# A change to a kernel

A Trainium2 kernel in Tile. Each change is traced through the code before it is run; then its result is given, and at the end why.

## The reference

~~~python
import math
import jax, jax.numpy as jnp
from jax import lax
import numpy as np
D_MODEL = 1024
BATCH = 1
SEQ = 512
DEPTH = 2
CHUNK = 64
EPS = 1e-6
NEG_INF = -1e30
N_BRANCH = 3
BR_WIDTH = 512
SGU_BLOCK = 128
SGU_GROUPS = 8
SGU_GROUP_DIM = BR_WIDTH // SGU_GROUPS
MLA_HEADS = 8
MLA_NOPE = 64
MLA_ROPE = 32
MLA_V = 64
MLA_QK = MLA_NOPE + MLA_ROPE
MLA_Q_RANK = 256
MLA_KV_RANK = 128
ROPE_BASE = 10000.0
Q_BLOCK = 128
CA_HEADS = 8
CA_HEAD_DIM = BR_WIDTH // CA_HEADS
LEFT_CHUNKS = 8
BAND = (LEFT_CHUNKS + 1) * CHUNK
REL_CLIP = 128
IN_WIDTHS = (BR_WIDTH, BR_WIDTH, BR_WIDTH,
             MLA_Q_RANK, MLA_KV_RANK, MLA_ROPE, BR_WIDTH,
             BR_WIDTH, BR_WIDTH, BR_WIDTH, BR_WIDTH,
             N_BRANCH * D_MODEL)
D_IN = sum(IN_WIDTHS)
kernel_name = "hybrid_sgu_mla_chunkattn_streaming"
def rmsnorm(x, g):
    xf = x.astype(jnp.float32)
    y = xf * lax.rsqrt(jnp.mean(xf * xf, axis=-1, keepdims=True) + EPS)
    return (y * g.astype(jnp.float32)).astype(x.dtype)
def layernorm(x, g, b):
    xf = x.astype(jnp.float32)
    mu = jnp.mean(xf, axis=-1, keepdims=True)
    xc = xf - mu
    y = xc * lax.rsqrt(jnp.mean(xc * xc, axis=-1, keepdims=True) + EPS)
    return (y * g.astype(jnp.float32) + b.astype(jnp.float32)).astype(x.dtype)
def apply_rope(x, pos):
    half = x.shape[-1] // 2
    inv = ROPE_BASE ** (-jnp.arange(half, dtype=jnp.float32) / half)
    ang = pos.astype(jnp.float32)[:, None] * inv[None, :]
    cos = jnp.cos(ang)[:, None, :]
    sin = jnp.sin(ang)[:, None, :]
    xf = x.astype(jnp.float32)
    x1, x2 = xf[..., :half], xf[..., half:]
    return jnp.concatenate([x1 * cos - x2 * sin, x1 * sin + x2 * cos], axis=-1).astype(x.dtype)
def sgu_mixer(u, v, ln_g, ln_b, w_s, b_s):
    B, S, _ = u.shape
    nb = S // SGU_BLOCK
    v = layernorm(v, ln_g, ln_b)
    vb = v.reshape(B, nb, SGU_BLOCK, SGU_GROUPS, SGU_GROUP_DIM)
    tri = jnp.tril(jnp.ones((SGU_BLOCK, SGU_BLOCK), dtype=bool))
    ws = jnp.where(tri[None], w_s, 0.0).astype(v.dtype)
    mixed = jnp.einsum('gts,bnsgc->bntgc', ws, vb) + b_s.T.astype(v.dtype)[None, None, :, :, None]
    return u * mixed.reshape(B, S, BR_WIDTH)
def mla_mixer(q_down, kv_down, k_rope_in, q_norm_g, kv_norm_g, w_uq, w_ukv, pos):
    B, S, _ = q_down.shape
    cq = rmsnorm(q_down, q_norm_g)
    q = (cq @ w_uq).reshape(B, S, MLA_HEADS, MLA_QK)
    q = jnp.concatenate([q[..., :MLA_NOPE], apply_rope(q[..., MLA_NOPE:], pos)], axis=-1)
    ckv = rmsnorm(kv_down, kv_norm_g)
    kv = (ckv @ w_ukv).reshape(B, S, MLA_HEADS, MLA_NOPE + MLA_V)
    k_nope, v = kv[..., :MLA_NOPE], kv[..., MLA_NOPE:]
    k_r = apply_rope(k_rope_in[:, :, None, :], pos)
    k = jnp.concatenate([k_nope, jnp.broadcast_to(k_r, (B, S, MLA_HEADS, MLA_ROPE))], axis=-1)
    scale = MLA_QK ** -0.5
    nqb = S // Q_BLOCK
    qb = q.reshape(B, nqb, Q_BLOCK, MLA_HEADS, MLA_QK).transpose(1, 0, 2, 3, 4)
    key_chunk = jnp.arange(S) // CHUNK
    def block(args):
        qi, bi = args
        s = jnp.einsum('bqhd,bkhd->bhqk', qi, k).astype(jnp.float32) * scale
        q_chunk = (bi * Q_BLOCK + jnp.arange(Q_BLOCK)) // CHUNK
        mask = key_chunk[None, :] <= q_chunk[:, None]
        s = jnp.where(mask[None, None], s, NEG_INF)
        p = jax.nn.softmax(s, axis=-1).astype(v.dtype)
        return jnp.einsum('bhqk,bkhd->bqhd', p, v)
    o = lax.map(block, (qb, jnp.arange(nqb)))
    return o.transpose(1, 0, 2, 3, 4).reshape(B, S, MLA_HEADS * MLA_V)
def chunk_band_mixer(q, k, v, rel_table):
    B, S, _ = q.shape
    nc = S // CHUNK
    pad = LEFT_CHUNKS * CHUNK
    q = q.reshape(B, S, CA_HEADS, CA_HEAD_DIM)
    k = k.reshape(B, S, CA_HEADS, CA_HEAD_DIM)
    v = v.reshape(B, S, CA_HEADS, CA_HEAD_DIM)
    kp = jnp.pad(k, ((0, 0), (pad, 0), (0, 0), (0, 0)))
    vp = jnp.pad(v, ((0, 0), (pad, 0), (0, 0), (0, 0)))
    qc = q.reshape(B, nc, CHUNK, CA_HEADS, CA_HEAD_DIM).transpose(1, 0, 2, 3, 4)
    i = jnp.arange(CHUNK)
    j = jnp.arange(BAND)
    dist = i[:, None] + pad - j[None, :]
    idx = jnp.clip(dist, -REL_CLIP, REL_CLIP) + REL_CLIP
    bias = rel_table[:, idx].astype(jnp.float32)
    scale = CA_HEAD_DIM ** -0.5
    def chunk(args):
        qi, ci = args
        kb = lax.dynamic_slice_in_dim(kp, ci * CHUNK, BAND, axis=1)
        vb = lax.dynamic_slice_in_dim(vp, ci * CHUNK, BAND, axis=1)
        s = jnp.einsum('bqhd,bkhd->bhqk', qi, kb).astype(jnp.float32) * scale + bias[None]
        valid = j >= (LEFT_CHUNKS - ci) * CHUNK
        s = jnp.where(valid[None, None, None, :], s, NEG_INF)
        p = jax.nn.softmax(s, axis=-1).astype(vb.dtype)
        return jnp.einsum('bhqk,bkhd->bqhd', p, vb)
    o = lax.map(chunk, (qc, jnp.arange(nc)))
    return o.transpose(1, 0, 2, 3, 4).reshape(B, S, BR_WIDTH)
def setup_inputs(seed: int = 0) -> dict:
    key = jax.random.key(seed)
    ks = jax.random.split(key, 16)
    f32 = jnp.float32
    L, D = DEPTH, D_MODEL
    nrm = lambda k, shape, s: jax.random.normal(k, shape, f32) * s
    return {
        "x": jax.random.normal(ks[0], (BATCH, SEQ, D), f32),
        "w_in": nrm(ks[1], (L, D, D_IN), D ** -0.5),
        "pre_g": 1.0 + nrm(ks[2], (L, D), 0.1),
        "post_g": 1.0 + nrm(ks[3], (L, D), 0.1),
        "sgu_ln_g": 1.0 + nrm(ks[4], (L, BR_WIDTH), 0.1),
        "sgu_ln_b": nrm(ks[5], (L, BR_WIDTH), 0.02),
        "sgu_w": nrm(ks[6], (L, SGU_GROUPS, SGU_BLOCK, SGU_BLOCK), SGU_BLOCK ** -0.5),
        "sgu_b": 1.0 + nrm(ks[7], (L, SGU_GROUPS, SGU_BLOCK), 0.1),
        "mla_q_norm_g": 1.0 + nrm(ks[8], (L, MLA_Q_RANK), 0.1),
        "mla_kv_norm_g": 1.0 + nrm(ks[9], (L, MLA_KV_RANK), 0.1),
        "mla_w_uq": nrm(ks[10], (L, MLA_Q_RANK, MLA_HEADS * MLA_QK), MLA_Q_RANK ** -0.5),
        "mla_w_ukv": nrm(ks[11], (L, MLA_KV_RANK, MLA_HEADS * (MLA_NOPE + MLA_V)), MLA_KV_RANK ** -0.5),
        "ca_rel_bias": nrm(ks[12], (L, CA_HEADS, 2 * REL_CLIP + 1), 0.5),
        "w_branch": nrm(ks[13], (L, N_BRANCH, BR_WIDTH, D), BR_WIDTH ** -0.5),
        "gate_b": nrm(ks[14], (L, N_BRANCH, D), 0.1),
        "w_out": nrm(ks[15], (L, D, D), D ** -0.5),
    }
def reference(x, w_in, pre_g, post_g, sgu_ln_g, sgu_ln_b, sgu_w, sgu_b,
              mla_q_norm_g, mla_kv_norm_g, mla_w_uq, mla_w_ukv, ca_rel_bias,
              w_branch, gate_b, w_out):
    B, S, D = x.shape
    pos = jnp.arange(S)
    offsets = [0]
    for w in IN_WIDTHS:
        offsets.append(offsets[-1] + w)
    for l in range(DEPTH):
        xn = rmsnorm(x, pre_g[l])
        proj = xn @ w_in[l]
        (u_a, v_a, z_a, qd_b, kvd_b, kr_b, z_b,
         q_c, k_c, v_c, z_c, g_logits) = [proj[..., offsets[n]:offsets[n + 1]] for n in range(len(IN_WIDTHS))]
        y_a = sgu_mixer(u_a, v_a, sgu_ln_g[l], sgu_ln_b[l], sgu_w[l], sgu_b[l]) * jax.nn.silu(z_a)
        y_b = mla_mixer(qd_b, kvd_b, kr_b, mla_q_norm_g[l], mla_kv_norm_g[l],
                        mla_w_uq[l], mla_w_ukv[l], pos) * jax.nn.silu(z_b)
        y_c = chunk_band_mixer(q_c, k_c, v_c, ca_rel_bias[l]) * jax.nn.silu(z_c)
        ys = jnp.stack([y_a, y_b, y_c], axis=2)
        br = jnp.einsum('bsnc,ncd->bsnd', ys, w_branch[l])
        gates = jax.nn.sigmoid(g_logits.reshape(B, S, N_BRANCH, D) + gate_b[l])
        merged = jnp.sum(gates * br, axis=2)
        x = x + rmsnorm(merged @ w_out[l], post_g[l])
    return x
_drawn_inputs = setup_inputs
def setup_inputs(seed=0):
    import zlib
    import numpy as np
    out = dict(_drawn_inputs(seed))
    spreads = {}
    factors = {'sgu_ln_b': 4.672, 'mla_q_norm_g': 4.733, 'mla_kv_norm_g': 2.946}
    for name, (base, spread) in spreads.items():
        noise = np.random.default_rng([zlib.crc32(name.encode()), seed]).standard_normal(out[name].shape)
        drawn = base * np.exp(spread * noise) if base else spread * noise
        out[name] = __import__('jax').numpy.asarray(drawn.astype(out[name].dtype))
    for name, factor in factors.items():
        out[name] = (out[name] * factor).astype(out[name].dtype)
    return out
~~~

## The kernel

This version passes the check below.

~~~python
from contextlib import ExitStack
import concourse.bass as bass
import concourse.tile as tile
from concourse import bass_utils, mybir
from concourse.masks import make_identity
from concourse._compat import with_exitstack
F32 = mybir.dt.float32
F32R = mybir.dt.float32r
AF = mybir.ActivationFunctionType
ALU = mybir.AluOpType
AX = mybir.AxisListType
PSUM = bass.MemoryType.PSUM
P = 128
L = 2
D = 1024
S = 512
KT = D // P
TB = S // P
BW = 512
BT = BW // P
H = 8
QK = 96
NOPE = 64
ROPE = 32
HALF = ROPE // 2
EPS = 1e-6
NEG = -1e30
PTS = 384
LAG = 2
RATES = ((26, 3.55), (31, 3.6), (35, 4.5), (39, 5.2), (99, 4.1))
def f32(ap):
    return ap.bitcast(F32)
@with_exitstack
def trunk_kernel(ctx, tc, x, wtm, wqd, wrv, wqk, wfm, wgate, wbr, wout,
                 cols, post_g, ln_g, ln_b, sgu_wt, rel, csnd, out):
    nc = tc.nc
    v_, s_, g_, t_ = nc.vector, nc.scalar, nc.gpsimd, nc.tensor
    cst = ctx.enter_context(tc.tile_pool(name="cst", bufs=1))
    wp = ctx.enter_context(tc.tile_pool(name="wp", bufs=4))
    wk = ctx.enter_context(tc.tile_pool(name="wk", bufs=1))
    sm = ctx.enter_context(tc.tile_pool(name="sm", bufs=4))
    psm = ctx.enter_context(tc.tile_pool(name="psm", bufs=3, space=PSUM))
    pss = ctx.enter_context(tc.tile_pool(name="pss", bufs=2, space=PSUM))
    pst = ctx.enter_context(tc.tile_pool(name="pst", bufs=2, space=PSUM))
    pso = ctx.enter_context(tc.tile_pool(name="pso", bufs=1, space=PSUM))
    dr = ctx.enter_context(tc.tile_pool(name="dr", bufs=1, space=bass.MemoryType.DRAM))
    ident = cst.tile([P, P], F32, name="ident")
    make_identity(nc, ident)
    mhalf = cst.tile([P, 1], F32, name="mhalf")
    g_.memset(mhalf, -0.5)
    A_h = cst.tile([P, KT, S], F32R, name="A_h")
    A_l = cst.tile([P, KT, S], F32R, name="A_l")
    mrg = cst.tile([P, KT, S], F32, name="mrg")
    YT = cst.tile([P, TB, BW], F32, name="YT")
    X = cst.tile([P, 2 * BT, S], F32R, name="X")
    QR = mrg[:, 5:7, :].rearrange("p a (c d) -> p (a c) d", d=256)
    krp = YT[:, :, 384:384 + ROPE]
    csn = YT[:, :, 416:448]
    cos, sin = csn[:, :, 0:HALF], csn[:, :, HALF:ROPE]
    vt = cst.tile([P, TB, 2 * BW], F32R, name="vt")
    PT_h = cst.tile([P, TB * PTS + P], F32R, name="PT_h")
    PT_l = cst.tile([P, TB * PTS + P], F32R, name="PT_l")
    x1 = dr.tile([S, D], F32, name="x1")
    ZB = 3 * PTS + 2 * P
    g_.memset(PT_h[:, ZB:ZB + P].bitcast(F32), 0.0)
    g_.memset(PT_l[:, ZB:ZB + P].bitcast(F32), 0.0)
    cnt = [0]
    def split_w(src_ap, cols, pool=True):
        return split_raw(load_raw(src_ap, cols), cols, pool)
    def load_raw(src_ap, cols):
        raw = wp.tile([P, 1024], F32, name="wraw", tag="wraw", bufs=4)
        nc.sync.dma_start(out=raw[:, :cols], in_=src_ap)
        return raw
    def after(ins, first):
        tc.add_manual_dep(ins.ins, first.ins.name,
                          mybir.DependencyInfo(mybir.DependencyClass.NoSync, mybir.DependencyReason.DATA),
                          reason="order in the queue")
    def split_raw(raw, cols, pool, first=None):
        hi = wp.tile([P, 1024], F32R, name="whi", tag="whi", bufs=4)
        lo = wp.tile([P, 1024], F32R, name="wlo", tag="wlo", bufs=4)
        s_.copy(out=hi[:, :cols], in_=raw[:, :cols])
        e = v_
        if pool:
            cnt[0] += 1
            e = g_ if cnt[0] % 2 == 0 else v_
        i = e.tensor_tensor(out=lo[:, :cols], in0=raw[:, :cols], in1=f32(hi[:, :cols]), op=ALU.subtract)
        if first is not None:
            after(i, first)
        return hi, lo
    def mm3(ps, lh, ll, rh, rl, start, stop):
        t_.matmul(out=ps, lhsT=lh, rhs=rh, start=start, stop=False)
        t_.matmul(out=ps, lhsT=lh, rhs=rl, start=False, stop=False)
        t_.matmul(out=ps, lhsT=ll, rhs=rh, start=False, stop=stop)
    def main():
        return psm.tile([P, S], F32, name="pm", tag="pm")
    def tpsum():
        return pst.tile([P, S], F32, name="pt", tag="pt")
    def small(tag, n, bufs=4):
        return sm.tile([P, n], F32, name=tag, tag=tag, bufs=bufs)
    def rstd_of(ssum, n):
        r = small("rs", 2)
        g_.tensor_scalar(out=r[:, 1:2], in0=ssum, scalar1=1.0 / n, scalar2=EPS, op0=ALU.mult, op1=ALU.add)
        g_.tensor_tensor(out=r[:, 0:1], in0=r[:, 1:2], in1=mhalf[:, 0:1], op=ALU.pow)
        return r
    def rstd_rows(ss):
        r = small("rs", 2)
        v_.scalar_tensor_tensor(out=r[:, 1:2], in0=ss[:, 0:1], scalar=EPS, in1=ss[:, 1:2], op0=ALU.add, op1=ALU.add)
        g_.tensor_tensor(out=r[:, 0:1], in0=r[:, 1:2], in1=mhalf[:, 0:1], op=ALU.pow)
        return r
    def x_rows(tb):
        return mrg[:, 2 * tb:2 * tb + 2, :]
    def qtile(nm):
        return wk.tile([P, S], F32R, name=nm, tag="qk", bufs=10)
    def bk_t(n):
        return wk.tile([P, n], F32, name="bk", tag="bk", bufs=2)
    def tmp_t():
        return wk.tile([P, S], F32, name="tmp", tag="tmp", bufs=3)
    def p_t(qb):
        return wk.tile([P, (qb + 1) * P], F32, name=f"pp{qb}", tag=f"pp{qb}", bufs=1)
    def norm_x(tb, c):
        xr = x_rows(tb)
        ss = small("ss", 2)
        j = tmp_t()
        for hf in range(2):
            s_.activation(out=j, in_=xr[:, hf, :], func=AF.Square, scale=D ** -0.5, accum_out=ss[:, hf:hf + 1])
        r = rstd_rows(ss)
        for hf in range(2):
            xs = tmp_t()
            i = v_.tensor_scalar(out=xs, in0=xr[:, hf, :], scalar1=r[:, 0:1], scalar2=None, op0=ALU.mult)
            pt = tpsum()
            for k in range(4):
                t_.transpose(pt[:, k * P:(k + 1) * P], xs[:, k * P:(k + 1) * P], ident)
            for k in range(4):
                d = hf * 4 + k
                sl = (slice(None), d, slice(tb * P, (tb + 1) * P))
                pg = c["pre"][:, d:d + 1]
                s_.activation(out=A_h[sl], in_=pt[:, k * P:(k + 1) * P], func=AF.Copy, scale=pg)
                v_.scalar_tensor_tensor(out=A_l[sl], in0=pt[:, k * P:(k + 1) * P], scalar=pg,
                                        in1=f32(A_h[sl]), op0=ALU.mult, op1=ALU.subtract)
        return i
    def load_consts(l):
        t = cst.tile([P, 4 * KT + H + 3], F32, name=f"col_{l}")
        nc.sync.dma_start(out=t, in_=cols[l])
        c = {"pre": t[:, 0:KT], "gb": t[:, KT:4 * KT], "sb": t[:, 4 * KT:4 * KT + H], "mg": t[:, 4 * KT + H:]}
        c["gbh"] = cst.tile([P, 3 * KT], F32, name=f"gbh_{l}")
        g_.tensor_scalar(out=c["gbh"], in0=c["gb"], scalar1=0.5, scalar2=None, op0=ALU.mult)
        return c
    def tm_unit(pieces, n, tb, c0=0, c1=None):
        c1 = n if c1 is None else c1
        ps = main()
        tbs = slice(tb * P, (tb + 1) * P)
        for j, (hi, lo) in enumerate(pieces):
            for kk in range(2):
                kt = 2 * j + kk
                cs = slice(kk * n + c0, kk * n + c1)
                mm3(ps[:, :c1 - c0], A_h[:, kt, tbs], A_l[:, kt, tbs], hi[:, cs], lo[:, cs], kt == 0, kt == KT - 1)
        return ps
    def fm_unit(src, done):
        hi, lo = split_w(src, 1024)
        ps = main()
        for kt in range(KT):
            mm3(ps, hi[:, kt * P:(kt + 1) * P], lo[:, kt * P:(kt + 1) * P],
                A_h[:, kt, :], A_l[:, kt, :], kt == 0, kt == KT - 1)
            if kt == KT // 2 - 1:
                yield 2.56
        done(ps)
        yield 2.56
    def split_ps(hi, lo, ps, scale=None):
        if scale is None:
            s_.copy(out=hi, in_=ps)
            v_.tensor_tensor(out=lo, in0=ps, in1=f32(hi), op=ALU.subtract)
        else:
            s_.activation(out=hi, in_=ps, func=AF.Copy, scale=scale)
            v_.scalar_tensor_tensor(out=lo, in0=ps, scalar=scale, in1=f32(hi), op0=ALU.mult, op1=ALU.subtract)
    def silu2(ps, long):
        th = tmp_t()
        s_.activation(out=th, in_=ps, func=AF.Tanh, scale=0.5)
        zs = wk.tile([P, S], F32, name="zs", tag="zs", bufs=2) if long else th
        v_.scalar_tensor_tensor(out=zs, in0=th, scalar=1.0, in1=ps, op0=ALU.add, op1=ALU.mult)
        return zs
    def yb_pair():
        return (wk.tile([P, S], F32R, name="ybh", tag="ybh", bufs=4),
                wk.tile([P, S], F32R, name="ybl", tag="ybl", bufs=4))
    def x_pair(k):
        return X[:, k, :], X[:, BT + k, :]
    def gate_units(l, c, i, ys, last):
        for m in range(KT):
            ths = []
            def tanh(ps):
                th = tmp_t()
                s_.activation(out=th, in_=ps, func=AF.Tanh, scale=0.5,
                              bias=c["gbh"][:, i * KT + m:i * KT + m + 1])
                ths.append(th)
            yield from fm_unit(wgate[l, i * KT + m], tanh)
            th = ths[0]
            bh, bl = split_w(wbr[l, i, m], BW)
            pb = main()
            for kt in range(BT):
                mm3(pb, bh[:, kt * P:(kt + 1) * P], bl[:, kt * P:(kt + 1) * P],
                    ys[kt][0], ys[kt][1], kt == 0, kt == BT - 1)
            if i == 0:
                v_.scalar_tensor_tensor(out=mrg[:, m, :], in0=th, scalar=1.0, in1=pb, op0=ALU.add, op1=ALU.mult)
            else:
                v_.scalar_tensor_tensor(out=th, in0=th, scalar=1.0, in1=pb, op0=ALU.add, op1=ALU.mult)
                e = v_ if last else g_
                e.tensor_tensor(out=mrg[:, m, :], in0=mrg[:, m, :], in1=th, op=ALU.add)
            yield 2.56
    def sgu_v(l):
        lng = wk.tile([P, S], F32, name="lng", tag="zs", bufs=2)
        lnb = wk.tile([P, S], F32, name="lnb", tag="zs", bufs=2)
        nc.sync.dma_start(out=lng, in_=ln_g[l:l + 1, :].broadcast_to([P, BW]))
        nc.sync.dma_start(out=lnb, in_=ln_b[l:l + 1, :].broadcast_to([P, BW]))
        pv = [split_w(wtm[l, 0, j], 1024, False) for j in range(4)]
        for tb in range(TB):
            ps = tm_unit(pv, BW, tb)
            st = small("bn", 10, 2)
            mv, r = st[:, 6:8], st[:, 9:10]
            v_.bn_stats(out=st[:, 0:6], in_=ps)
            v_.bn_aggr(out=mv, in_=st[:, 0:6])
            g_.tensor_scalar(out=st[:, 8:9], in0=mv[:, 1:2], scalar1=EPS, scalar2=None, op0=ALU.add)
            g_.tensor_tensor(out=r, in0=st[:, 8:9], in1=mhalf[:, 0:1], op=ALU.pow)
            vn = tmp_t()
            v_.scalar_tensor_tensor(out=vn, in0=ps, scalar=mv[:, 0:1], in1=lng, op0=ALU.subtract, op1=ALU.mult)
            v_.scalar_tensor_tensor(out=vn, in0=vn, scalar=r, in1=lnb, op0=ALU.mult, op1=ALU.add)
            hi, lo = x_pair(tb)
            s_.copy(out=hi, in_=vn)
            v_.tensor_tensor(out=lo, in0=vn, in1=f32(hi), op=ALU.subtract)
            yield 5.1
    def sgu_w(l):
        raw = wp.tile([P, 1024], F32, name="wraw", tag="wraw", bufs=4)
        nc.sync.dma_start(out=raw, in_=sgu_wt[l])
        g_.affine_select(out=raw.rearrange("p (g t) -> p g t", g=H), in_=raw.rearrange("p (g t) -> p g t", g=H),
                         pattern=[[0, H], [1, P]], compare_op=ALU.is_ge, fill=0.0, base=0, channel_multiplier=-1)
        wh, wl = PT_h[:, 0:1024], PT_l[:, 0:1024]
        s_.copy(out=wh, in_=raw)
        v_.tensor_tensor(out=wl, in0=raw, in1=f32(wh), op=ALU.subtract)
    def sgu_mix(l, c):
        wh, wl = PT_h[:, 0:1024], PT_l[:, 0:1024]
        for g in range(H):
            gs = slice(g * P, (g + 1) * P)
            cs = slice(g * 64, (g + 1) * 64)
            ps = pss.tile([P, S], F32, name="ps_s", tag="ps_s")
            po = ps[:, 0:TB * 64].rearrange("p (b c) -> p b c", b=TB)
            mm3(po, wh[:, gs], wl[:, gs], X[:, 0:BT, cs], X[:, BT:2 * BT, cs], True, True)
            s_.activation(out=mrg[:, 0:TB, cs], in_=po, func=AF.Identity, bias=c["sb"][:, g:g + 1])
            if g % 4 == 3:
                yield 1.3
    def sgu_u(l):
        pu = [split_w(wtm[l, 1, j], 1024, False) for j in range(4)]
        for tb in range(TB):
            ps = tm_unit(pu, BW, tb)
            v_.tensor_tensor(out=mrg[:, tb, :], in0=ps, in1=mrg[:, tb, :], op=ALU.mult)
            yield 5.1
    def sgu_z(l):
        pz = [split_w(wtm[l, 2, j], 1024, False) for j in range(4)]
        for tb in range(TB):
            ps = tm_unit(pz, BW, tb)
            zs = silu2(ps, False)
            v_.tensor_tensor(out=mrg[:, tb, :], in0=mrg[:, tb, :], in1=zs, op=ALU.mult)
            yield 5.1
    def sgu_y(ys):
        for k in range(BT):
            pt = tpsum()
            for tb in range(TB):
                t_.transpose(pt[:, tb * P:(tb + 1) * P], mrg[:, tb, k * P:(k + 1) * P], ident)
            y = x_pair(k)
            split_ps(y[0], y[1], pt)
            ys.append(y)
            yield 0.3
    def ca_qk(l, kind, p, qk):
        a, b = qtile("qa"), qtile("qb")
        kl = qtile("kl") if kind else None
        qk[(kind, p)] = (a, b, kl)
        lo, hi = slice(0, 64), slice(64, 128)
        def done(ps):
            if kind == 0:
                for t, r, o in ((a, lo, hi), (b, hi, lo)):
                    s_.activation(out=t[r], in_=ps[r], func=AF.Copy, scale=0.125)
                    v_.scalar_tensor_tensor(out=t[o], in0=ps[r], scalar=0.125, in1=f32(t[r]),
                                            op0=ALU.mult, op1=ALU.subtract)
            else:
                for t, r, o in ((a, lo, hi), (b, hi, lo)):
                    s_.copy(out=t[r], in_=ps[r])
                    v_.tensor_tensor(out=kl[r], in0=ps[r], in1=f32(t[r]), op=ALU.subtract)
                    s_.copy(out=t[o], in_=ps[r])
        yield from fm_unit(wfm[l, kind * 4 + p], done)
    def z_unit(l, kind, p, zd):
        def done(ps):
            zd[p] = silu2(ps, True)
        yield from fm_unit(wfm[l, kind * 4 + p], done)
    def norm_p(pp, n, se, rc):
        v_.reciprocal(out=rc, in_=se)
        v_.tensor_scalar(out=pp[:, :n], in0=pp[:, :n], scalar1=rc, scalar2=None, op0=ALU.mult)
    def turn_p(pp, qb):
        n = (qb + 1) * P
        pt = tpsum()
        for kb in range(qb + 1):
            t_.transpose(pt[:, kb * P:(kb + 1) * P], pp[:, kb * P:(kb + 1) * P], ident)
        src = pt[:, :n].rearrange("p (k q) -> p k q", k=qb + 1)
        def dst(T):
            b = T[:, qb * P:(qb + 1) * P]
            return bass.AP(b.tensor, b.offset, [list(b.ap[0]), [PTS, qb + 1], [1, P]])
        s_.copy(out=dst(PT_h), in_=src)
        v_.tensor_tensor(out=dst(PT_l), in0=src, in1=f32(dst(PT_h)), op=ALU.subtract)
    def av(h):
        po = pso.tile([P, S], F32, name="po", tag="po")
        for kb in range(TB):
            q0 = min(kb, 2) * P
            n = S - q0
            o = kb * PTS + q0
            lv = vt[:, kb, h * P:(h + 1) * P]
            t_.matmul(out=po[:, q0:], lhsT=lv, rhs=PT_h[:, o:o + n], start=kb == 0, stop=False)
            t_.matmul(out=po[:, q0:], lhsT=lv, rhs=PT_l[:, o:o + n], start=False, stop=kb == TB - 1)
        return po
    def add_halves(po, yo, j):
        tt = tmp_t()
        s_.copy(out=tt[0:64], in_=po[64:128])
        v_.tensor_tensor(out=yo[64 * j:64 * j + 64], in0=po[0:64], in1=tt[0:64], op=ALU.add)
    def finish_y(yo, zs, y, e):
        e.tensor_tensor(out=yo, in0=yo, in1=zs, op=ALU.mult)
        s_.copy(out=y[0], in_=yo)
        v_.tensor_tensor(out=y[1], in0=yo, in1=f32(y[0]), op=ALU.subtract)
        return y
    def split_v(tb, hs, ps_v, nh):
        dv = vt[:, tb, hs * P:(hs + nh) * P].rearrange("p (h s c) -> p h s c", s=2, c=64)
        s_.copy(out=dv[:, :, 0, :], in_=ps_v)
        v_.tensor_tensor(out=dv[:, :, 1, :], in0=ps_v, in1=f32(dv[:, :, 0, :]), op=ALU.subtract)
    def ca_v(l):
        pc = [split_w(wtm[l, 3, j], 1024, False) for j in range(4)]
        for tb in range(TB):
            ps = tm_unit(pc, BW, tb)
            split_v(tb, 0, ps.rearrange("p (h c) -> p h c", c=64), H)
            yield 5.1
    def ca_bias(l, h):
        bias = bk_t(S)
        nc.sync.dma_start(out=bias, in_=rel[l, h])
        g_.memset(bias[0:64, S - 64:S], NEG)
        return bias
    def ca_p(h, qb, q, k, bias):
        j = h % 2
        bs = slice(j * 64, j * 64 + 64)
        qs = slice(qb * P, (qb + 1) * P)
        n = (qb + 1) * P
        nn = max(n, 256)
        ps = pss.tile([P, S], F32, name="ps_s", tag="ps_s")
        t_.matmul(out=ps[:, :nn], lhsT=q[j][:, qs], rhs=k[j][:, :nn], start=True, stop=False)
        t_.matmul(out=ps[:, :nn], lhsT=q[j][bs, qs], rhs=k[2][bs, :nn], start=False, stop=True)
        pp = p_t(qb)
        st = small("st", 4)
        mx, nm, se = st[:, 0:1], st[:, 1:2], st[:, 2:3]
        v_.tensor_tensor_reduce(out=pp[:, :n], in0=ps[:, :n], in1=bias[:, S - n:S], scale=1.0, scalar=-3e38,
                                op0=ALU.add, op1=ALU.max, accum_out=mx)
        v_.tensor_scalar(out=nm, in0=mx, scalar1=-1.0, scalar2=None, op0=ALU.mult)
        s_.activation(out=pp[:, :n], in_=pp[:, :n], func=AF.Exp, bias=nm, accum_out=se)
        norm_p(pp, n, st[:, 2:3], st[:, 3:4])
        return pp
    def mla_p(h, qb, t, r, krs):
        a, b, kl = t
        bs = slice((h % 2) * 64, (h % 2) * 64 + 64)
        qs = slice(qb * P, (qb + 1) * P)
        n = (qb + 1) * P
        nn = max(n, 256)
        ps = pss.tile([P, S], F32, name="ps_s", tag="ps_s")
        t_.matmul(out=ps[:, :nn], lhsT=a[:, qs], rhs=b[:, :nn], start=True, stop=False)
        t_.matmul(out=ps[:, :nn], lhsT=a[bs, qs], rhs=kl[bs, :nn], start=False, stop=False)
        t_.matmul(out=ps[:, :nn], lhsT=r[0:QK, qs], rhs=krs[0:QK, :nn], start=False, stop=True)
        v_.memset(ps[0:64, n - 64:n], NEG)
        st = small("st", 4)
        nm, se = st[:, 1:2], st[:, 2:3]
        v_.tensor_reduce(out=nm, in_=ps[:, :n], axis=AX.X, op=ALU.max, negate=True)
        pp = p_t(qb)
        s_.activation(out=pp[:, :n], in_=ps[:, :n], func=AF.Exp, bias=nm, accum_out=se)
        norm_p(pp, n, st[:, 2:3], st[:, 3:4])
        return pp
    def rope(e, x1_, x2_, cs, sn, view):
        ts = [tmp_t(), tmp_t()]
        tv = [view(ts[i // 2][:, (i % 2) * 256:(i % 2) * 256 + 256]) for i in range(4)]
        e.tensor_tensor(out=tv[0], in0=x1_, in1=cs, op=ALU.mult)
        e.tensor_tensor(out=tv[1], in0=x2_, in1=sn, op=ALU.mult)
        e.tensor_tensor(out=tv[2], in0=x1_, in1=sn, op=ALU.mult)
        e.tensor_tensor(out=tv[3], in0=x2_, in1=cs, op=ALU.mult)
        e.tensor_tensor(out=x1_, in0=tv[0], in1=tv[1], op=ALU.subtract)
        e.tensor_tensor(out=x2_, in0=tv[2], in1=tv[3], op=ALU.add)
    def mla_down(l, st, raws, first=None):
        pc = [split_raw(raws[j], 832, False, first) if j < len(raws) else split_w(wqd[l, j], 832, False) for j in range(4)]
        for tb in range(TB):
            ps = tm_unit(pc, 416, tb)
            ss = small("ss", 2)
            j = tmp_t()
            s_.activation(out=j[:, 0:256], in_=ps[:, 0:256], func=AF.Square, accum_out=ss[:, 0:1])
            s_.activation(out=j[:, 256:384], in_=ps[:, 256:384], func=AF.Square, accum_out=ss[:, 1:2])
            s_.copy(out=krp[:, tb, :], in_=ps[:, 384:416])
            rq = rstd_of(ss[:, 0:1], 256)
            rk = rstd_of(ss[:, 1:2], 128)
            v_.tensor_scalar(out=YT[:, tb, 0:256], in0=ps[:, 0:256], scalar1=rq[:, 0:1], scalar2=None, op0=ALU.mult)
            v_.tensor_scalar(out=YT[:, tb, 256:384], in0=ps[:, 256:384], scalar1=rk[:, 0:1], scalar2=None,
                             op0=ALU.mult)
            yield 4.2
        rope(g_, krp[:, :, 0:HALF], krp[:, :, HALF:ROPE], cos, sin,
             lambda t: t[:, 0:64].rearrange("p (a b) -> p a b", b=HALF))
    def mla_c(c, st):
        ct = []
        for k in range(3):
            pt = tpsum()
            for tb in range(TB):
                t_.transpose(pt[:, tb * P:(tb + 1) * P], YT[:, tb, k * P:(k + 1) * P], ident)
            y = yb_pair()
            mg = c["mg"][:, k:k + 1]
            s_.activation(out=y[0], in_=pt, func=AF.Copy, scale=mg)
            v_.scalar_tensor_tensor(out=y[1], in0=pt, scalar=mg, in1=f32(y[0]), op0=ALU.mult, op1=ALU.subtract)
            ct.append(y)
            yield 0.3
        st["ct"] = ct
    def mla_rope(l, st):
        ct = st["ct"]
        wh, wl = split_w(wrv[l], 1024, False)
        for tb in range(TB):
            tbs = slice(tb * P, (tb + 1) * P)
            ps = main()
            for kt in range(2):
                ks = slice(kt * 256, (kt + 1) * 256)
                mm3(ps[:, 0:256], ct[kt][0][:, tbs], ct[kt][1][:, tbs], wh[:, ks], wl[:, ks], kt == 0, kt == 1)
            s_.copy(out=QR[:, tb, :], in_=ps[:, 0:256])
            if tb % 2 == 1:
                yield 1.3
        qv = QR.rearrange("p t (h c) -> p t h c", c=ROPE)
        sh = [P, TB, 4, HALF]
        for hh in range(2):
            q4 = qv[:, :, hh * 4:hh * 4 + 4, :]
            rope(v_, q4[:, :, :, 0:HALF], q4[:, :, :, HALF:ROPE],
                 cos.unsqueeze(2).broadcast_to(sh), sin.unsqueeze(2).broadcast_to(sh),
                 lambda t: t.rearrange("p (a h b) -> p a h b", h=4, b=HALF))
        for tb in range(TB):
            ps = main()
            mm3(ps, ct[2][0][:, tb * P:(tb + 1) * P], ct[2][1][:, tb * P:(tb + 1) * P],
                wh[:, 512:1024], wl[:, 512:1024], True, True)
            split_v(tb, 0, ps.rearrange("p (h c) -> p h c", c=64), H)
            yield 0.64
        krs = wk.tile([P, S], F32R, name="krs", tag="bk", bufs=2)
        pt = tpsum()
        for tb in range(TB):
            t_.transpose(pt[0:ROPE, tb * P:(tb + 1) * P], krp[:, tb, :], ident)
        s_.copy(out=krs[0:32], in_=pt[0:32])
        v_.tensor_tensor(out=krs[64:96], in0=pt[0:32], in1=f32(krs[0:32]), op=ALU.subtract)
        s_.copy(out=krs[32:64], in_=pt[0:32])
        st["krs"] = krs
        for hh in range(2):
            pt = tpsum()
            for tb in range(TB):
                t_.transpose(pt[:, tb * P:(tb + 1) * P], QR[:, tb, hh * P:(hh + 1) * P], ident)
            split_ps(YT[:, 2 * hh, :].bitcast(F32R), YT[:, 2 * hh + 1, :], pt, QK ** -0.5)
            yield 0.5
    def rope_stack(h, d):
        r = qtile("qr")
        hh, j = divmod(h, 4)
        rs = slice(j * 32, j * 32 + 32)
        v_.tensor_copy(out=r[0:32], in_=YT[rs, 2 * hh, :])
        s_.copy(out=r[32:64], in_=YT[rs, 2 * hh + 1, :])
        g_.tensor_copy(out=r[64:96], in_=YT[rs, 2 * hh, :])
        d[h] = r
    def mla_heads(p, q, k, scale, d, rd):
        lo, hi = slice(0, 64), slice(64, 128)
        kl = None
        for h, r, o in ((0, lo, hi), (1, hi, lo)):
            a, b = qtile("qa"), qtile("ka")
            split_ps(a[r], a[o], q[r], scale)
            s_.copy(out=b[r], in_=k[r])
            s_.copy(out=b[o], in_=k[r])
            if h == 0:
                rope_stack(2 * p, rd)
                kl = qtile("kl")
            v_.tensor_tensor(out=kl[r], in0=k[r], in1=f32(b[r]), op=ALU.subtract)
            d[2 * p + h] = (a, b, kl)
    def mla_pair(l, p, st, d, rd):
        ct = st["ct"]
        wh, wl = split_w(wqk[l, p], 384, False)
        ps = main()
        for kt in range(2):
            ks = slice(kt * P, (kt + 1) * P)
            mm3(ps, wh[:, ks], wl[:, ks], ct[kt][0], ct[kt][1], kt == 0, kt == 1)
        pk = main()
        mm3(pk, wh[:, 256:384], wl[:, 256:384], ct[2][0], ct[2][1], True, True)
        if p < 3:
            mla_heads(p, ps, pk, QK ** -0.5, d, rd)
        else:
            s_.activation(out=mrg[:, 5, :], in_=ps, func=AF.Copy, scale=QK ** -0.5)
            s_.copy(out=mrg[:, 6, :], in_=pk)
            del st["ct"]
        yield 1.92
    def run(gen):
        r = None
        for r in gen:
            pass
        return r
    def step(gen):
        return next(gen, None)
    raws = []
    for tb in range(TB):
        for hf in range(2):
            nc.sync.dma_start(out=x_rows(tb)[:, hf, :], in_=x[tb * P:(tb + 1) * P, hf * 512:(hf + 1) * 512])
        if tb == 0:
            cl = [load_consts(0)]
            raws += [load_raw(wqd[0, j], 832) for j in range(2)]
        if tb == 1:
            raws.append(load_raw(wqd[0, 2], 832))
    first = norm_x(0, cl[0])
    norm_x(1, cl[0])
    dgen = None
    for l in range(L):
        c = cl[l]
        qk, zc, zb, st = {}, {}, {}, {}
        ya, yc, yb = [], [], []
        if l == 0:
            dgen = mla_down(l, st, raws, first)
            del raws
            step(dgen)
            norm_x(2, c)
            norm_x(3, c)
            cl.append(load_consts(1))
        else:
            st = st1
        nc.sync.dma_start(out=csn, in_=csnd)
        run(dgen)
        sgu_w(l)
        vgen = sgu_v(l)
        step(vgen)
        run(mla_c(c, st))
        run(vgen)
        run(z_unit(l, 3, 0, zb))
        rgen = mla_rope(l, st)
        step(rgen)
        step(rgen)
        run(z_unit(l, 3, 1, zb))
        run(rgen)
        bq, br = {}, {}
        run(mla_pair(l, 0, st, bq, br))
        run(sgu_mix(l, c))
        ugen = sgu_u(l)
        step(ugen)
        step(ugen)
        rope_stack(1, br)
        ga = gate_units(l, c, 0, ya, False)
        gb = gate_units(l, c, 1, yb, False)
        gc = gate_units(l, c, 2, yc, True)
        def part(g, n, k=3):
            for _ in range(k * n):
                yield next(g)
        units = [(0, ugen), (3, mla_pair(l, 1, st, bq, br)), (0, sgu_z(l)), (0, sgu_y(ya)),
                 (11, mla_pair(l, 2, st, bq, br)), (11, mla_pair(l, 3, st, bq, br)), (11, z_unit(l, 3, 2, zb)), (0, part(ga, 3)), (19, z_unit(l, 3, 3, zb)),
                 (0, part(ga, 2)), (26, part(ga, 1)), (27, ca_qk(l, 0, 0, qk)), (27, ca_qk(l, 1, 0, qk)),
                 (26, part(ga, 1)),
                 (31, ca_qk(l, 0, 1, qk)), (31, ca_qk(l, 1, 1, qk)), (35, ca_v(l)), (35, part(ga, 1)),
                 (35, z_unit(l, 2, 0, zc)), (39, ca_qk(l, 0, 2, qk)), (39, ca_qk(l, 1, 2, qk)), (35, part(gb, 2)),
                 (35, z_unit(l, 2, 1, zc)), (47, ca_qk(l, 0, 3, qk)), (47, ca_qk(l, 1, 3, qk)), (35, part(gb, 2)),
                 (43, z_unit(l, 2, 2, zc)), (35, part(gb, 2)), (51, z_unit(l, 2, 3, zc)), (35, part(gb, 2)),
                 (60, part(gc, 2, 1))]
        credit = 0.0
        pps, bias, yo = {}, {}, None
        NS = 16 * TB
        for i in range(NS + LAG + 1):
            h, qb = divmod(i, TB)
            if h < H:
                pps[i] = mla_p(h, qb, bq[h], br[h], st["krs"])
                if qb == TB - 1:
                    del bq[h], br[h]
            elif h < 2 * H:
                p = (h - H) // 2
                pps[i] = ca_p(h - H, qb, qk[(0, p)], qk[(1, p)], bias[h - H])
                if qb == TB - 1:
                    del bias[h - H]
                    if h % 2 == 1:
                        del qk[(0, p)], qk[(1, p)]
            if H <= h + 1 < 2 * H and qb == 1:
                bias[h + 1 - H] = ca_bias(l, h + 1 - H)
            if i == 20:
                mla_heads(3, mrg[:, 5, :], mrg[:, 6, :], None, bq, br)
            if i in (8, 16, 24):
                rope_stack(h + 1, br)
            ha, qa = divmod(i - LAG - 1, TB)
            if i > LAG and qa == TB - 1:
                p = (ha % H) // 2
                if ha % 2 == 0:
                    yo = wk.tile([P, S], F32, name="yo", tag="yo", bufs=1)
                add_halves(av(ha % H), yo, ha % 2)
                if ha % 2 == 1:
                    if ha < H:
                        yb.append(finish_y(yo, zb.pop(p), yb_pair(), g_))
                    else:
                        yc.append(finish_y(yo, zc.pop(p), x_pair(p), v_ if p == 3 else g_))
            if LAG <= i < NS + LAG:
                turn_p(pps.pop(i - LAG), (i - LAG) % TB)
            credit += next(r for n, r in RATES if i < n)
            while credit > 0 and units and units[0][0] <= i:
                t = next(units[0][1], None)
                if t is None:
                    units.pop(0)
                else:
                    credit -= t
        for u in units:
            run(u[1])
        run(gc)
        for m in range(KT):
            s_.activation(out=A_h[:, m, :], in_=mrg[:, m, :], func=AF.Copy, scale=0.25)
            v_.scalar_tensor_tensor(out=A_l[:, m, :], in0=mrg[:, m, :], scalar=0.25, in1=f32(A_h[:, m, :]),
                                    op0=ALU.mult, op1=ALU.subtract)
        pg = []
        for hf in range(2):
            t = bk_t(S)
            nc.sync.dma_start(out=t, in_=post_g[l:l + 1, hf * 512:(hf + 1) * 512].broadcast_to([P, 512]))
            pg.append(t)
        xsrc, xdst = (x, x1) if l == 0 else (x1, out)
        sss = []
        for tb in range(TB):
            nc.sync.dma_start(out=x_rows(tb), in_=xsrc[tb * P:(tb + 1) * P, :].rearrange("p (a b) -> p a b", a=2))
        for hf in range(2):
            po = [split_w(wout[l, hf, j], 1024, False) for j in range(4)]
            for tb in range(TB):
                parts = [(0, 256), (256, 512)] if (l, hf, tb) == (L - 1, 1, TB - 1) else [(0, 512)]
                if hf == 0:
                    sss.append(small("sso", 3))
                ss = sss[tb]
                o = YT[:, tb, :] if hf == 0 else tmp_t()
                for k, (c0, c1) in enumerate(parts):
                    ps = tm_unit(po, BW, tb, c0, c1)[:, :c1 - c0]
                    if hf == 1 and l < L - 1 and tb > 0:
                        norm_x(tb - 1, cl[l + 1])
                    s_.activation(out=tmp_t()[:, :c1 - c0], in_=ps, func=AF.Square, scale=D ** -0.5,
                                  accum_out=ss[:, hf + k:hf + k + 1])
                    v_.tensor_tensor(out=o[:, c0:c1], in0=ps, in1=pg[hf][:, c0:c1], op=ALU.mult)
                if hf == 0:
                    continue
                if len(parts) == 2:
                    v_.tensor_tensor(out=ss[:, 1:2], in0=ss[:, 1:2], in1=ss[:, 2:3], op=ALU.add)
                r = rstd_rows(ss)
                xr = x_rows(tb)
                for k, src in enumerate((YT[:, tb, :], o)):
                    v_.scalar_tensor_tensor(out=xr[:, k, :], in0=src, scalar=r[:, 0:1], in1=xr[:, k, :],
                                            op0=ALU.mult, op1=ALU.add)
                    nc.sync.dma_start(out=xdst[tb * P:(tb + 1) * P, k * 512:(k + 1) * 512], in_=xr[:, k, :])
        if l < L - 1:
            st1 = {}
            dgen = mla_down(l + 1, st1, [])
            step(dgen)
            norm_x(TB - 1, cl[l + 1])
_INS = ['x', 'wtm', 'wqd', 'wrv', 'wqk', 'wfm', 'wgate', 'wbr', 'wout', 'cols', 'post_g', 'ln_g', 'ln_b',
        'sgu_wt', 'rel', 'csnd']
_OUTS = [((512, 1024), 'float32')]
def _layout(i):
    import numpy as np
    x = np.asarray(i['x'])
    w = np.asarray(i['w_in'])
    def tm(a, n):
        K = a.shape[1]
        return a.reshape(L, K // 256, 2, P, n).transpose(0, 1, 3, 2, 4).reshape(L, K // 256, P, 2 * n)
    def fm(a):
        K, M = a.shape[1:]
        return a.reshape(L, K // P, P, M // P, P).transpose(0, 3, 2, 1, 4).reshape(L, M // P, P, K)
    r = {'x': x.reshape(S, D)}
    r['wtm'] = np.stack([tm(w[:, :, a:a + 512], 512) for a in (512, 0, 1024, 3488)], 1)
    r['wqd'] = tm(w[:, :, 1536:1952], 416)
    r['wfm'] = fm(np.concatenate([w[:, :, a:a + 512] for a in (2464, 2976, 4000, 1952)], 2))
    r['wgate'] = fm(w[:, :, 4512:])
    uq = np.asarray(i['mla_w_uq'])
    uq = np.asarray(i['mla_w_uq']).reshape(L, 2, P, H, QK).transpose(0, 2, 1, 3, 4)
    ukv = np.asarray(i['mla_w_ukv']).reshape(L, P, H, 2, 64)
    r['wrv'] = np.concatenate([uq[..., NOPE:].reshape(L, P, 512), ukv[:, :, :, 1].reshape(L, P, 512)], 2)
    r['wqk'] = np.concatenate([uq[..., :NOPE].reshape(L, P, 2, 4, P).transpose(0, 3, 1, 2, 4).reshape(L, 4, P, 256),
                               ukv[:, :, :, 0].reshape(L, P, 4, P).transpose(0, 2, 1, 3)], 3)
    wb = np.asarray(i['w_branch'])
    r['wbr'] = wb.reshape(L, 3, BT, P, KT, P).transpose(0, 1, 4, 3, 2, 5).reshape(L, 3, KT, P, BW)
    wo = np.asarray(i['w_out'])
    r['wout'] = np.stack([tm(wo[:, :, h * 512:(h + 1) * 512], 512) for h in range(2)], 1)
    def col(a):
        return a.reshape(L, -1, P).transpose(0, 2, 1)
    r['cols'] = np.concatenate([col(np.asarray(i['pre_g'])), col(np.asarray(i['gate_b']).reshape(L, 3 * D)),
                                np.asarray(i['sgu_b']).transpose(0, 2, 1), col(np.asarray(i['mla_q_norm_g'])),
                                col(np.asarray(i['mla_kv_norm_g']))], 2)
    r['post_g'] = np.asarray(i['post_g'])
    r['ln_g'] = np.asarray(i['sgu_ln_g'])
    r['ln_b'] = np.asarray(i['sgu_ln_b'])
    r['sgu_wt'] = np.asarray(i['sgu_w']).transpose(0, 3, 1, 2).reshape(L, P, H * P)
    d = 384 + np.arange(P)[:, None] - np.arange(S)[None, :]
    r['rel'] = np.asarray(i['ca_rel_bias'])[:, :, np.clip(d, -128, 128) + 128]
    inv = (np.float32(10000.0) ** (-np.arange(HALF, dtype=np.float32) / np.float32(HALF))).astype(np.float32)
    ang = np.arange(S, dtype=np.float32)[:, None] * inv[None, :]
    r['csnd'] = np.concatenate([f(ang).astype(np.float32).reshape(TB, P, HALF).transpose(1, 0, 2)
                                for f in (np.cos, np.sin)], 2)
    return r
def kernel(**inputs):
    import numpy as _np
    import concourse.bacc as _bacc
    import concourse.tile as _tile
    from concourse import mybir as _mybir
    from concourse.bass_utils import run_bass_kernel_spmd as _run
    lay = _layout(inputs)
    nc = _bacc.Bacc("TRN2", target_bir_lowering=False, num_devices=1)
    arrays, args = {}, []
    for name in _INS:
        a = _np.ascontiguousarray(lay[name])
        arrays[f"in_{name}_dram"] = a
        args.append(nc.dram_tensor(f"in_{name}_dram", a.shape, _mybir.dt.from_np(a.dtype), kind="ExternalInput").ap())
    for i, (shape, dtype) in enumerate(_OUTS):
        dt = _mybir.dt.from_np(_np.dtype(dtype))
        args.append(nc.dram_tensor(f"out_{i}_dram", shape, dt, kind="ExternalOutput").ap())
    with _tile.TileContext(nc) as tc:
        trunk_kernel(tc, *args)
    r = _run(nc, [arrays], core_ids=[0])
    return r.results[0]["out_0_dram"].reshape(1, S, D)
~~~

## The check

Each version is built for the chip and then run in the instruction-level simulator with its race detector on. The run must end, and the outputs must be finite and agree with the reference within bounds. A version can fail by a data race, a semaphore race, a deadlock, NaN or inf, wrong values, a read of memory that it has not written, or a refusal by the build. The simulator fills memory that was never written with NaN and refuses most reads of bytes that still belong to an earlier tile. Tile gives a tile its slot at its first write; tiles of one tag take their slots in the order in which the code first writes them, while other ready work may be reordered; a deadlock over slots is found when the kernel is built.

## Change 1, to the kernel above

~~~diff
--- before.py
+++ after.py
@@ -26,7 +26,7 @@
 EPS = 1e-6
 NEG = -1e30
 PTS = 384
-LAG = 2
+LAG = 4
 RATES = ((26, 3.55), (31, 3.6), (35, 4.5), (39, 5.2), (99, 4.1))
 def f32(ap):
     return ap.bitcast(F32)
~~~

### Trace

1. There is one hunk: `LAG = 2` becomes `LAG = 4`. It moves three places: the trip count `range(NS + LAG + 1)`, the `av` trip through `divmod(i - LAG - 1, TB)`, and `turn_p(pps.pop(i - LAG), (i - LAG) % TB)`. Tags whose lifetimes move are pp0..pp3 (bufs=1), zs (2), ybh/ybl (4), yo (1), po (1), pt (2), tmp (3). No shape changes, so there is no space sum.

2. Loop ends. NS = 64, so i runs 0..68. Scores are made for i = 0..63. Turns run at i = 4..67 and pop keys 0..63, each present. The qb passed is `(i - 4) % 4`, that of the popped tile. `av` needs (i-5) % 4 == 3: i = 8, 12, ..., 68, covering heads 0..15. At i = 68 h is 17, so both score branches are skipped. `RATES` ends at 99, so `next` finds an entry.

3. PT contents. At i = 7 the last block of head 0 is turned. At i = 8 `av(0)` is traced above `turn_p` of tile 4, which begins head 1. Thus head 0 is read before its overwrite in program order, and Tile orders that WAR. At i = 68 `av(7)` reads after the turn at 67. The zero blocks are not touched. Closed.

4. Suspicion: `p_t(qb)` has bufs=1. At i = 4 `mla_p` writes a second pp0, while the first pp0 is still to be read by `turn_p`, later in the same trip. Is this a cycle? The new tile's first write is the Exp at MLA, or `tensor_tensor_reduce` at CA. It waits for the old tile's last accessor, `t_.transpose(pt[...], pp[...], ident)`. That transpose needs the old pp (normalised four trips ago) and a pt slot, freed by the copy and subtract of an earlier turn. It needs neither the new pp nor its Exp. The matmuls before it on TensorE need a ps_s slot, freed by earlier score trips, and at every fourth trip a po slot freed by the previous `add_halves`. The chain ends in earlier trips. The cost is lost overlap only. At i = 63 the same holds for pp3; no pp is written after it.

5. zs, with two slots. zb[0] and zb[1] hold both on entry. `finish_y` for pair 0 moves from i = 10 to i = 12, while zb[2] has threshold 11. Credit by i = 11 is 12 * 3.55 = 42.6. Work before threshold 11: 10.2 + 1.92 + 20.4 + 1.2 = 33.72. The remaining 8.88 pays both MLA pairs (3.84) and leaves 5.04; the first half unit leaves 2.48, and the second runs `done`. So zb[2] is traced at i = 11, before zb[0]'s reader.

6. Does that wait close on itself? zb[2]'s VectorE write waits for `e.tensor_tensor(out=yo, in0=yo, in1=zs, op=ALU.mult)` at i = 12. That needs `add_halves` at 12: a tmp slot, po, and PT of head 1. The waiting unit holds one pm of 3 and one tmp of 3, so the next tmp exists. The yb pair takes the fourth slot beside three `ct`. None of these needs zb[2]. The `add_halves` VectorE add stands later in code than the waiting write; a fixed VectorE program order would close a cycle. Other ready work may pass a slot wait, so the add is scheduled first. No cycle.

7. Later zs trips. zb[3]: work through part(ga, 3) is 65.72 and credit at i = 19 is 71, so it is traced at 19, while zb[1]'s reader is at 20; same shape, with the `ct` slots already readable to their end by the pairs traced at 11. zc[0] comes at 35 or later, after zb[2]'s finish at 28. zc[1] comes at 39 or later, after 36. zc[2] and zc[3], thresholds 43 and 51, come at 54 and 59 by credit, after the readers at 44 and 52; gate work between them takes two free pm slots and tmp slots and returns them without zs.

8. Lists read by index. `yb` is complete at i = 36; `gb` stands behind units with threshold 39, so `ys[kt]` exists. `part(gc, 2, 1)` takes only the two fm_unit yields, and the third step runs after the loop, when `yc` (complete at 68) has four entries. yc's `x_pair` writes begin at 44, later than before, behind ga's reads. Score-side lifetimes (qk, bk, mrg 5 and 6) do not use LAG.

9. Weighing. Values, indices and semaphores hold, since Tile orders all accesses. The riskiest access is zb[2]'s slot, traced before zb[0]'s reader; it closes because the `finish_y` multiply depends on nothing behind that write and ready VectorE work may pass it. The one remaining risk is a build deadlock if the scheduler cannot pass it. The forecast is a pass, probably slower at the pp slots.

Verdict before the run: it passes the check (chance of passing: 75 in 100).

### Result

The version gave wrong values.

~~~text
output 0 (1, 512, 1024): relative error 5.067e-01 (under 2e-2 is asked for); farthest at (0, 298, 671): -3.3426034450531006 for 2.791315793991089
~~~

## Trying a fix

The message gives only a relative error of 0.507 and its farthest element; it names no tile, so the place is recounted from the code. `vt` is one tile: MLA's `av` reads it and `ca_v` rewrites it for all heads. `av(7)` of MLA stands at i = 31 + LAG + 1. `LAG = 4` moves that from 34 to 36, but `ca_v` keeps threshold 35. Work ahead of it is 122.04 and credit at i = 35 is 133.5, so three `ca_v` blocks are traced at 35. Head 7 then multiplies its probabilities by chunk-attention values in three of four blocks. Tile keeps that program order. The repair must place `ca_v` behind `av(7)`, yet ahead of `av(8)` at i = 40. Its threshold does so and keeps the lag; no other printed threshold guards a LAG-moved read of shared storage this way.

~~~diff
--- before.py
+++ after.py
@@ -550,5 +550,5 @@
                  (0, part(ga, 2)), (26, part(ga, 1)), (27, ca_qk(l, 0, 0, qk)), (27, ca_qk(l, 1, 0, qk)),
                  (26, part(ga, 1)),
-                 (31, ca_qk(l, 0, 1, qk)), (31, ca_qk(l, 1, 1, qk)), (35, ca_v(l)), (35, part(ga, 1)),
+                 (31, ca_qk(l, 0, 1, qk)), (31, ca_qk(l, 1, 1, qk)), (36, ca_v(l)), (35, part(ga, 1)),
                  (35, z_unit(l, 2, 0, zc)), (39, ca_qk(l, 0, 2, qk)), (39, ca_qk(l, 1, 2, qk)), (35, part(gb, 2)),
                  (35, z_unit(l, 2, 1, zc)), (47, ca_qk(l, 0, 3, qk)), (47, ca_qk(l, 1, 3, qk)), (35, part(gb, 2)),
~~~

Units follow `av` within a trip, so threshold 36 traces `ca_v` after `av(7)`. Credit at 36 is 138.7 - 122.04 = 16.66, enough to trace all four blocks there, leaving -3.74, the same balance as before; later units keep their trips, and `av(8)` at 40 finds its values. No tile is added. The new risk is four pm tiles in one trip waiting on `av(7)`, which stands earlier and needs none of them. A pass is likely. Chance of passing: 93 in 100.

The patched version passed the check.

The run confirms that opening `ca_v` one trip later restores the values; it was not run on a chip. Where the try writes `av(8)`, head 8 is meant: the printed call is `av(ha % H)`, which is `av(0)` at i = 40. The patch cures the fault and keeps the whole lag. It gives up starting three `ca_v` blocks in trip 35, so that trip's fill-in work is empty. A separate `vt` for chunk attention would be another place to mend, if its space were available.

## Why change 1 failed

The deciding rule is that Tile keeps the traced order between a write to a tile and another access to the same bytes. An overwrite traced before a read is carried out in that order, so the run reports no race, only wrong values. The rule rests on Tile's tracking of dependences in program order; the trip numbers rest on the printed code. Before the change, `av(7)` at i = 34 stood one trip ahead of the `ca_v` threshold, and nothing else protected head 7's values. A chip would compute the same wrong product, since the dataflow itself is wrong (not run).

The trace in hindsight. No step visited `vt`: step 1's list of lifetimes that move names rotating tags and leaves out this `cst` tile, whose last MLA read moves with LAG. Step 3 checked `av` against `turn_p` for PT alone, and step 8 truly said that the score-side lifetimes "do not use LAG", but did not go on to the other operand of `av`. Step 9 then said "Values, indices and semaphores hold, since Tile orders all accesses", which is false of the values: it assumes that the traced order is the intended one.

Step 8 had the decisive number: `yb` complete at i = 36. Setting that against `(35, ca_v(l))`, and against `split_v` writing `vt` for all H heads, would have shown the fault.

Steps 4 to 7 spent the effort on slot deadlocks over pp and zs. The failing version built and ran, so none arose, and step 9 was wrong to call zb[2]'s slot the riskiest access and a build deadlock "The one remaining risk". The patched version keeps the same pp and zs orders and passed, which bears out those steps' conclusion that neither deadlocks; step 6's claim about a fixed VectorE order stayed hypothetical.

To carry over. When a pipeline lag changes, recompute the trip of each moved read or write of a persistent buffer and compare it with the trips at which other phases write or read that buffer.
